# A change to a kernel

A Trainium2 kernel in raw Bass. Each change is traced through the code before it is run; then its result is given, and at the end why.

## The inputs

From the reference program:

~~~python
D_MODEL = 1024
BATCH = 1
SEQ = 256
DEPTH = 2
MEM_LEN = 256
EPS = 1e-6
D_FF = 2816
CONV_WIDTH = 3
CONV_CH = D_MODEL // 2
SWA_HEADS = 8
SWA_KV_HEADS = 2
SWA_HEAD_DIM = 64
WINDOW = 128
MOBA_HEADS = 8
MOBA_KV_HEADS = 4
MOBA_HEAD_DIM = D_MODEL // MOBA_HEADS
MOBA_BLOCK = 256
MOBA_TOPK = 3
MOBA_Q_CHUNK = 16
REL_BUCKETS = 32
REL_MAX_DIST = 128
REL_HEADS = SWA_HEADS
XA_HEADS = 4
XA_HEAD_DIM = 128
XA_W = XA_HEADS * XA_HEAD_DIM
N_EVEN = (DEPTH + 1) // 2
N_ODD = DEPTH // 2
SWA_Q_W = SWA_HEADS * SWA_HEAD_DIM
SWA_KV_W = SWA_KV_HEADS * SWA_HEAD_DIM
EVEN_IN = 3 * CONV_CH + SWA_Q_W + 2 * SWA_KV_W
EVEN_MIX = CONV_CH + SWA_Q_W
MOBA_Q_W = MOBA_HEADS * MOBA_HEAD_DIM
MOBA_KV_W = MOBA_KV_HEADS * MOBA_HEAD_DIM
ODD_IN = MOBA_Q_W + 2 * MOBA_KV_W
DEPTH_2 = 1
CHUNK = 64
D_PLE = 256
D_CONV = 512
CONV_WIDTH_2 = 31
N_HEADS_GLA = 4
D_GLA_K = 256
D_GLA_V = 512
HEAD_K = D_GLA_K // N_HEADS_GLA
HEAD_V = D_GLA_V // N_HEADS_GLA
GATE_RANK = 16
GATE_TAU = 16.0
def setup_inputs(seed=0):
    out = dict(first_inputs(seed))
    for name, value in second_inputs(seed + 1).items():
        if name != "x":
            out[name + "_2"] = value
    return out
def setup_inputs(seed=0):
    import zlib
    import numpy as np
    out = dict(_drawn_inputs(seed))
    spreads = {}
    factors = {'ffn1_norm': 3.516,
     'ev_sinks': 4.247,
     'xa_norm': 8.0,
     'mem_norm': 8.0,
     'ffn2_norm': 5.214,
     'conv_b_2': 3.878,
     'conv_ln_g_2': 3.096,
     'conv_ln_b_2': 8.0,
     'gate_b_2': 3.905,
     'gla_norm_2': 3.432,
     'ffn2_norm_2': 3.567,
     'ple_norm_2': 7.155}
    for name, (base, spread) in spreads.items():
        noise = np.random.default_rng([zlib.crc32(name.encode()), seed]).standard_normal(out[name].shape)
        drawn = base * np.exp(spread * noise) if base else spread * noise
        out[name] = __import__('jax').numpy.asarray(drawn.astype(out[name].dtype))
    for name, factor in factors.items():
        out[name] = (out[name] * factor).astype(out[name].dtype)
    return out
~~~

## The kernel

This version passes the check below. Parts that the changes do not touch are left out, as marked.

~~~python
from contextlib import ExitStack
import numpy as np
import concourse.bass as bass
from concourse import mybir
P = 128
T = 256
NT = T // P
D = 1024
KD = D // P
FF = 2816
UC = 256
NJ = FF // UC
# ... lines 13 to 20 left out
NAT_BEFORE_2 = 7 + 4 + 2 + 4
# ... lines 22 to 29 left out
ROWS, COLS, PAIRED, RANK, WIDE = "rows", "cols", "paired", "rank", "wide"
GATE_RANK = 16
CONV_TAPS = 31
CONV_GROUP = 32
CONV_STRIPS = P // CONV_GROUP
CONV_STEPS = 8
CONV_BANK = (0, 1, 2, 3)
GLU_WIDTH = 288
STRIP = 256 + CONV_STEPS - 1
SCORE_BANKS = ((6, 7), (0, 3))
OUT_BANKS = (6, 7)
F32 = mybir.dt.float32
F32R = mybir.dt.float32r
U32 = mybir.dt.uint32
ALU = mybir.AluOpType
ACT = mybir.ActivationFunctionType
AX = mybir.AxisListType
VECTORS, COL_OF, _at = [], {}, 0
for _input, _name, _n in (("ffn1_norm", "ffn1", 16), ("mem_norm", "mem", 8), ("mix_norm", "mix", 16),
# ... lines 49 to 55 stand in the diff
COL_OF["first_taps"] = _at
N_COLS = _at + 31
FIRST_COLS = 24
FIRST_ROWS = 16
def bucket_starts():
    d = np.arange(256)
    nf = np.maximum(d, 1).astype(np.float32)
    large = 16 + (np.log(nf / np.float32(16)) / np.float32(np.log(8.0)) * np.float32(16)).astype(np.int32)
    b = np.where(d < 16, d, np.minimum(large, 31))
# ... lines 65 to 72 left out
    def next(self, name, n=1):
        self.seen[name] += n
        self.eng.wait_ge(self.sems[name], self.seen[name])
    def skip(self, name, n):
        self.seen[name] += n
def build(nc, a, out):
# ... lines 79 to 153 left out
    with ExitStack() as ctx:
        def sb(name, shape, dt=F32):
            return ctx.enter_context(nc.sbuf_tensor(name, shape, dt))
        raw = sb("raw", [P, RAW, 2 * HALF])
        w_hi = sb("w_hi", [P, SPL, HALF], F32R)
        w_lo = sb("w_lo", [P, SPL, HALF], F32R)
        x = sb("x", [P, NT, D])
        xT = sb("xT", [P, KD, 2, T], F32R)
        xT_hi, xT_lo = xT[:, :, 0, :], xT[:, :, 1, :]
        yT_hi = sb("yT_hi", [P, KD, T], F32R)
        yT_lo = sb("yT_lo", [P, KD, T], F32R)
        memT_hi = sb("memT_hi", [P, KD, T], F32R)
        memT_lo = sb("memT_lo", [P, KD, T], F32R)
        hid_hi = sb("hid_hi", [P, 4, T], F32R)
        hid_lo = sb("hid_lo", [P, 4, T], F32R)
# ... lines 169 to 175 stand in the diff
        diag = sb("diag", [P, NT, P])
        scale_row = sb("scale_row", [P, T])
        small = sb("small", [P, 256])
        rank_w = sb("rank_w", [P, T])
        rank_x = sb("rank_x", [P, T])
        table = sb("table", [8, 32])
        spread = sb("spread", [8, 384])
        bank = ctx.enter_context(nc.psum_tensor("bank", [P, 8, 512], F32))
# ... lines 184 to 197 left out
        mem_in = arena[:, 8192:10240].rearrange("p (t d) -> p t d", t=NT)
        junk = arena[:, 0:1024]
        result = arena[:, 0:2048].rearrange("p (t d) -> p t d", t=NT)
# ... lines 201 to 208 left out
        v_sb = arena[:, 9216:10240].rearrange("p (t d) -> p t d", t=NT)
        mem_k = arena[:, 10240:11264].rearrange("p (h t) -> p h t", t=T)
        mem_v = arena[:, 11264:12288].rearrange("p (t d) -> p t d", t=NT)
        col_rows = arena[:, 2176:2560].rearrange("p (a c) -> p a c", a=3)
        swa_vT = arena[:, 8960:9216]
        swa_k, swa_v = k_sb[:, 0, :], arena[:, 9216:9472].rearrange("p (t d) -> p t d", t=NT)
# ... lines 215 to 219 left out
        PAD = CONV_TAPS - 1
# ... lines 221 to 225 left out
        g_v = arena[:, 4224:5248].rearrange("p (t d) -> p t d", t=NT)
        g_r = arena[:, 5248:6272].rearrange("p (t d) -> p t d", t=NT)
        g_z, g_l, g_cum = arena[:, 6272:6784], arena[:, 6784:7296], arena[:, 7296:7808]
        e_pos, e_neg, e_end = arena[:, 7808:8320], arena[:, 8320:8832], arena[:, 8832:9344]
        q_dec, q_neg = g_z, g_l
        k_neg, k_pos, k_end = arena[:, 9344:9856], arena[:, 9856:10368], arena[:, 10368:10880]
        k_nat = bias[:, 6:8, :].rearrange("p a c -> p (a c)")
        score = arena[:, 10880:11904].rearrange("p (h c) -> p h c", h=2)
        ones = arena[:, 11904:12032]
        ln_rstd = e_end[:, 0:T]
# ... lines 236 to 242 stand in the diff
        squares = arena[:, 7168:9216].rearrange("p (t d) -> p t d", t=NT)
        ple_gate = arena[:, 9216:11264].rearrange("p (t d) -> p t d", t=NT)
        groups_of_pair = 2 * CONV_STRIPS
        strips = [arena[:, at:at + groups_of_pair * STRIP].rearrange("p (g c) -> p g c", c=STRIP) for at in (7268, 2120)]
        def tap_weights(tile):
            m = (memT_lo if tile >= 2 else memT_hi)[:, :, :].rearrange("p k t -> p (k t)").bitcast(F32)
            return m[:, (tile % 2) * HALF:(tile % 2 + 1) * HALF].rearrange("p (j c) -> p j c", c=CONV_GROUP)
        spread_dram = nc.dram_tensor("spread_dram", [8, 384], F32).ap()
# ... lines 251 to 257 stand in the diff
            residual mean_sq mem_rstd_ready mem_normed diag_ready scale_psum scale_ready scaled xT_psum xT_hi_ready xT_lo_ready acc_ready
            gate_part_ready up_part_ready gate_summed up_summed gate_scaled up_scaled act_gate_ready hidden_ready hidden_hi_ready hidden_lo_ready
            q_ready proj_sb nat_sb vT_ready v_psum scores first_rows max_ready exp_ready probs_ready probT_psum probT_even probT_odd
            out_psum y_hi_ready y_lo_ready conv_v_ready conv_ready conv_tap dve_step act_step
            rank_psum decays gla_operands gla_scores score_ready kv_psum states_ready ln_ready
            k_nat_psum k_nat_ready glu_ready glu_stored first_strips_loaded second_strips_loaded conv_psum conv_evac o_square gated mean_psum var_in var_psum gate_ready gate_added with_gain first_guess pool_root ple_rstd_ready final_sq_ready final_rstd_ready act_result dve_result""".split()
        sem = {n: ctx.enter_context(nc.semaphore(n)) for n in names}
        raw_ready = [ctx.enter_context(nc.semaphore(f"raw_ready{i}")) for i in range(RAW)]
        block = ctx.enter_context(nc.Block())
        def d_bank(t, n):
# ... lines 268 to 294 left out
        def _(sp):
            def load(u, src, i=None):
# ... lines 297 to 314 left out
                if u == 0:
# ... lines 316 to 318 left out
                    for n in range(4):
                        part = slice(n * UC, (n + 1) * UC)
# ... lines 321 to 331 left out
            while u < len(units):
                if done < len(ffns) and u == ffns[done][0]:
# ... lines 334 to 340 left out
                    if u == 0:
                        sp.dma_start(mem_in[:, :, :], a["mem"][0].rearrange("(t p) d -> p t d", p=P))\
                            .then_inc(sem["mem_loaded"], 16)
                        sp.dma_start(sink, a["ev_sinks"].to_broadcast([P, 8])).then_inc(sem["sinks_loaded"], 16)
                        sp.dma_start(gain_row[:, :], a["final_norm"].rearrange("(a n) -> a n", a=1).to_broadcast([P, D]))\
# ... lines 346 to 364 left out
            for n in range(2):
                sp.wait_ge(sem["act_result"], n + 1)
                part = slice(n * 512, (n + 1) * 512)
                sp.dma_start(out_rows[:, 0, part], result[:, 0, part]).then_inc(sem["out_stored"], 16)
            sp.wait_ge(sem["dve_result"], 1)
            sp.dma_start(out_rows[:, 1, 512:D], result[:, 1, 512:D]).then_inc(sem["out_stored"], 16)
            sp.wait_ge(sem["out_stored"], 16 * 4)
        @block.gpsimd
        def _(pool):
# ... lines 374 to 381 left out
            with nc.allow_non_contiguous_dma(reason="1024 values by channel"):
                pool.dma_start(cols[:, FIRST_ROWS:FIRST_COLS], a["mem_norm"].rearrange("(k p) -> p k", p=P))\
# ... lines 384 to 386 left out
            for b in range(32):
                lo, hi = 256 - starts[b + 1], 256 - starts[b]
                last = pool.tensor_copy(spread[:, lo:hi], table[:, b:b + 1].to_broadcast([8, hi - lo]))
                last.then_inc(sem["spread_ready"], 1)
            pool.wait_ge(sem["spread_ready"], 32)
            pool.dma_start(spread_dram, spread[:, :]).then_inc(sem["spread_stored"], 16)
            pool.memset(col_rows[P - CONV_GROUP:P, 1, :], 0.0).then_inc(sem["rows_zero"], 1)
            for name, n, at in VECTORS[2:]:
                if name != "conv_w_2":
                    pool.dma_start(col_rows[at % P:at % P + n, at // P, :], rows_of_vector(a[name]))\
# ... lines 397 to 401 left out
            for r in range(CONV_STRIPS):
                taps = a["conv_w_2"][0, r * CONV_STEPS:min((r + 1) * CONV_STEPS, CONV_TAPS), :]
                n = taps.shape[0] * (4 * P // CONV_GROUP)
                pool.dma_start(col_rows[0:n, 1, r * CONV_GROUP:(r + 1) * CONV_GROUP],
                               taps.rearrange("j (s c) -> (j s) c", c=CONV_GROUP)).then_inc(sem["vectors_loaded"], 16)
            pool.wait_ge(sem["spread_stored"], 16)
            pool.dma_start(bass.AP(shift_dram.tensor, 0, [[8 * 512 + 1, P], [512, 8], [1, 384]]),
                           bass.AP(spread_dram.tensor, 0, [[0, P], [384, 8], [1, 384]])).then_inc(sem["spread_shifted"], 16)
            pool.wait_ge(sem["spread_shifted"], 16)
            by_distance = shift_dram[:, :, P - 1:P - 1 + T]
            pool.dma_start(bias[:, :, :], by_distance).then_inc(sem["bias_loaded"], 16)
            pool.wait_ge(sem["bias_loaded"], 16)
# ... lines 414 to 416 left out
            for n, m in enumerate((conv_c[:, 0, :], conv_u, conv_c[:, 1, :], conv_u, conv_b[:, 0, :], conv_b[:, 1, :])):
                pool.wait_ge(sem["nat_sb"], (1, 2, 4, 5, 6, 7)[n])
# ... lines 419 to 422 left out
            pool.dma_start(bias[:, :, :], by_distance).then_inc(sem["bias_loaded"], 16)
# ... lines 424 to 444 left out
            for half, m in enumerate((memT_hi, memT_lo)):
                m = m[:, :, :].rearrange("p k t -> p (k t)").bitcast(F32)
                for tile in range(1 - half, 2):
                    with pool.Fori(0, CONV_STEPS) as j:
                        for n in range(CONV_STRIPS):
                            tap = cols[:, bass.ds(16 * j + (w + 4 * (2 * half + tile) + n), 1)]
                            pool.tensor_tensor(m[:, bass.ds(j * (4 * g) + (tile * HALF + n * g), g)], one_of_group[:, :],
                                               tap.to_broadcast([P, g]), ALU.mult).then_inc(sem["tap_diags"], 1)
            pool.wait_ge(sem["scale_ready"], 8)
            for n in range(2):
                pool.wait_ge(sem["nat_sb"], NAT_BEFORE_2 + 1 + 2 * n)
# ... lines 456 to 479 left out
        def _(act):
            c = Counter(act, sem)
            v_next = [0]
            def split(i=None, v=None):
                v = v_next[0] if v is None else v
                if v >= n_half:
                    return
                slot = (v // 2) % RAW
                if v % 2 == 0:
                    need = landed[v // 2]
                    act.wait_ge(raw_ready[slot], need if i is None else need + 16 * LOOP_HALVES // 2 // RAW * i)
                if v >= SPL:
                    need = v - SPL + 1
                    act.wait_ge(sem["half_done"], need if i is None else need + LOOP_HALVES * i)
                src, hi, _ = raw_half(v)
                act.activation(hi, src, ACT.Copy).then_inc(sem["hi_ready"], 1)
                if i is None:
                    v_next[0] += 1
            def splits(n):
                for _ in range(n):
                    split()
# ... lines 501 to 528 left out
            def ffn_step(f, j, i=None, after_sums=None, after_hidden=None, after_low=None):
# ... lines 530 to 534 left out
                def gate_low():
                    act.wait_ge(sem["half_done"], plus(g_half + 2, LOOP_HALVES))
                    act.activation(gate_part[:, :, :], bank[:, 0:2, T:2 * T], ACT.Copy).then_inc(sem["gate_part_ready"], 1)
                def up_low():
                    act.wait_ge(sem["half_done"], plus(g_half + 4, LOOP_HALVES))
                    act.activation(up_part[:, :, :], bank[:, 2:4, T:2 * T], ACT.Copy).then_inc(sem["up_part_ready"], 1)
# ... lines 541 to 564 left out
                act.activation(hid_hi[:, 2 * jb:2 * jb + 2, :], hidden[:, jb, :].rearrange("p (s t) -> p s t", s=2),
                               ACT.Copy).then_inc(sem["hidden_hi_ready"], 1)
# ... lines 567 to 610 left out
            def evac(n, dst, b, func=ACT.Copy, src=None):
                act.wait_ge(sem["half_done"], n)
                src = bank[:, b, :] if src is None else src
                act.activation(dst, src, func).then_inc(sem["nat_sb"], 1)
            def evac_nat(n, dst, b, func=ACT.Copy):
# ... lines 616 to 618 left out
                last.then_inc(sem["nat_sb"], 1)
            def evac_rows(n, dst, b, scaled=True):
                for t in range(NT):
# ... lines 622 to 625 left out
                    act.activation(dst[:, t, :], bank[:, b + t, :], ACT.Copy, scale=rstd[:, t:t + 1] if scaled else 1.0)\
                        .then_inc(sem["nat_sb"], 1)
            def halves(m):
                return m.rearrange("p (s t) -> p s t", s=2)
            def evac_q(n, b):
                act.wait_ge(sem["half_done"], n)
                act.activation(q_sb[:, 2 * b:2 * b + 2, :], halves(bank[:, b, :]), ACT.Copy).then_inc(sem["q_ready"], 1)
            def softmax_exp(groups, sinks, from_psum=False):
                for g, (t, heads, nk) in enumerate(groups):
                    c.next("max_ready")
                    for n in range(len(heads)):
# ... lines 637 to 639 left out
                        last = act.activation(dst, src, ACT.Exp, bias=neg_max[:, m:m + 1],
                                              scale=q_scale[:, t:t + 1] if from_psum else 1.0,
# ... lines 642 to 647 left out
            def probT_copies(groups, which):
                for g in range(len(groups)):
                    c.next("probT_psum")
                    if g % 2 == which:
                        act.activation(probT[:, g, :], bank[:, PROBT_BANK[g], :], ACT.Copy)\
                            .then_inc(sem["probT_even"], 1)
            def y_hi(n_banks, dst):
                for n in range(n_banks):
                    c.next("out_psum")
                    d, s = dst(n)
                    act.activation(d, s, ACT.Copy).then_inc(sem["y_hi_ready"], 1)
# ... lines 659 to 661 left out
            for n in range(4):
                xT_his(COL_OF["ffn1"], xT_hi, ks=range(2 * n, 2 * n + 2))
# ... lines 664 to 668 left out
                last = act.activation(hi, src, ACT.Copy)
# ... lines 670 to 675 left out
            act.activation(hi, src, ACT.Copy).then_inc(sem["second_hi_ready"], 1)
            act.wait_ge(raw_ready[1], landed[1])
            src, hi, _ = both_halves(1, 4, KD)
            act.activation(hi, src, ACT.Copy).then_inc(sem["hi_ready"], 2)
            v_next[0] = 4
            def first_squares():
                split()
                for n in range(4):
                    act.wait_ge(sem[f"x{n}_loaded"], 16)
                for t in range(NT):
                    mean_square(t)
            ffn(after_low=first_squares)
            norm(COL_OF["mix"])
# ... lines 689 to 699 left out
            act.activation(swa_vT, bank[:, 5, 0:T], ACT.Copy).then_inc(sem["vT_ready"], 1)
            splits(1)
            c.next("v_psum")
            for t in range(NT):
                last = act.activation(swa_v[:, t, :], bank[:, 7, t * P:(t + 1) * P], ACT.Copy,
                                      scale=rstd[:, t:t + 1])
            last.then_inc(sem["nat_sb"], 1)
# ... lines 707 to 720 left out
            y_hi(4, lambda n: (yT_hi[:, 4 + 2 * (n % 2):6 + 2 * (n % 2), (n // 2) * P:(n // 2 + 1) * P],
                               bank[:, swa_y_bank(n // 2, n % 2), 0:T].rearrange("p (i q) -> p i q", i=2)))
            splits(2)
            for n in range(2):
                act.wait_ge(sem["conv_ready"], n + 1)
                act.activation(yT_hi[:, 2 * n:2 * n + 2, :], halves(conv_y[:, n, :]), ACT.Copy).then_inc(sem["y_hi_ready"], 1)
            splits(6)
            def cross(l):
                norm(COL_OF["xa"] + KD * l)
# ... lines 730 to 734 left out
                if l == 0:
                    for n in range(2):
                        evac(v + 6 + 2 * n, mem_k[:, 2 * n:2 * n + 2, :], 4 + n, src=halves(bank[:, 4 + n, :]))
# ... lines 738 to 744 left out
                y_hi(2, lambda n: (yT_hi[:, 2 * n:2 * n + 2, :], halves(bank[:, XA_BANK + n, :])))
                splits(4)
            cross(0)
            norm(COL_OF["ffn2"])
            ffn()
            norm(COL_OF["ffn1"] + KD)
            ffn()
            norm(COL_OF["mix"] + KD)
# ... lines 753 to 766 left out
            evac(v + 18, mem_k[:, 0:2, :], 6, src=halves(bank[:, 6, :]))
            splits(2)
            evac(v + 20, mem_k[:, 2:4, :], 7, src=halves(bank[:, 7, :]))
            probT_copies(MOBA_GROUPS, 0)
            y_hi(4, lambda n: (yT_hi[:, 4 * (n // 2):4 * (n // 2) + 4, (n % 2) * P:(n % 2 + 1) * P],
                               bank[:, y_bank(n % 2, n // 2), :].rearrange("p (i q) -> p i q", i=4)))
            splits(8)
            cross(1)
            norm(COL_OF["ffn2"] + KD)
            ffn()
            def second_squares():
                for t in range(NT):
                    c.next("residual", 2)
# ... lines 780 to 786 stand in the diff
            v = v_next[0] - LEAD
            splits(5)
            c.next("decays")
            act.activation(g_l, g_l, ACT.Exp).then_inc(sem["act_step"], 1)
            c.next("act_step")
            act.activation(g_l, g_l, ACT.Ln, bias=1.0).then_inc(sem["act_step"], 1)
            c.next("act_step")
            splits(1)
            c.next("decays")
            act.activation(e_pos, g_cum, ACT.Exp, scale=1.0 / 16)
            act.activation(e_neg, g_cum, ACT.Exp, scale=-1.0 / 16).then_inc(sem["act_step"], 1)
            c.next("act_step")
            c.next("decays")
            act.activation(e_end, e_end, ACT.Exp, scale=1.0 / 16)
            act.activation(decay, decay_in, ACT.Exp, scale=1.0 / 16).then_inc(sem["act_step"], 1)
            c.next("act_step")
            def glu_store(pair):
                act.wait_ge(sem["glu_ready"], pair + 1)
                rows = glu_dram.rearrange("(n p) c -> p n c", p=P)
                tiles = slice(2 * pair + 1 - pair, 2 * pair + 2)
                act.dma_start(rows[:, tiles, :], glu[:, tiles, :])\
                    .then_inc(sem["glu_stored"], 16)
            def strip_loads(pair, name):
                act.wait_ge(sem["glu_stored"], 16 * (pair + 1))
                first = 0 if pair else CONV_STRIPS
                for r in range(CONV_STRIPS):
                    at = (pair * groups_of_pair + first) * CONV_GROUP * GLU_WIDTH + r * CONV_STEPS
                    shifted = bass.AP(glu_dram.tensor, at, [[GLU_WIDTH, CONV_GROUP], [CONV_GROUP * GLU_WIDTH, groups_of_pair - first],
# ... lines 815 to 817 left out
            for n in range(2):
                evac(v + 8 + 4 * n, glu[:, 2 * n:2 * n + 2, PAD:PAD + T], 1 + 3 * n, src=halves(bank[:, 1 + 3 * n, :]))
# ... lines 820 to 824 left out
                act.activation(m, m, ACT.Sigmoid).then_inc(sem["nat_sb"], 1)
                splits(2)
            def conv_evac(tile):
                c.next("conv_psum")
                at = COL_OF["conv_b_2"] + tile
                act.activation(conv_acc[:, tile, :], bank[:, CONV_BANK[tile], 0:T], ACT.Identity,
                               bias=cols[:, at:at + 1]).then_inc(sem["conv_evac"], 1)
# ... lines 832 to 835 left out
            act.activation(k_nat, bank[:, 4, :], ACT.Copy).then_inc(sem["k_nat_ready"], 1)
# ... lines 837 to 839 left out
            evac_rows(v + 18, g_v, 1)
            evac_nat(v + 20, g_r[:, :, 0:T], 5, func=ACT.Silu)
            splits(2)
            c.next("out_psum")
            for h in range(2):
                act.activation(score[:, h, :], bank[:, OUT_BANKS[h], :], ACT.Square).then_inc(sem["o_square"], 1)
            conv_evac(1)
            conv_evac(2)
# ... lines 848 to 854 stand in the diff
            for pair in (slice(0, 2), slice(2, 4)):
                c.next("ln_ready")
                for n in range(pair.start, pair.stop):
                    g, b = COL_OF["ln_g_2"] + n, COL_OF["ln_b_2"] + n
                    last = act.activation(conv_acc[:, n, :], centred[:, n, :], ACT.Silu, scale=cols[:, g:g + 1],
                                          bias=cols[:, b:b + 1])
                last.then_inc(sem["act_step"], 1)
                c.next("act_step")
                act.activation(yT_hi[:, pair, :], conv_acc[:, pair, :], ACT.Copy).then_inc(sem["y_hi_ready"], 1)
            splits(4)
            act.dma_start(p_in[:, :, :], a["p_2"][0, 0].rearrange("(t p) c -> p t c", p=P)).then_inc(sem["p_loaded"], 16)
            norm(COL_OF["ffn2_2"])
            ffn()
            norm(COL_OF["ple_2"])
            splits(10)
            def gate(t, c0, c1):
                act.activation(ple_gate[:, t, c0:c1], bank[:, 2 * t + c0 // 512, c0 % 512:c0 % 512 + c1 - c0], ACT.Sigmoid,
                               scale=rstd[:, t:t + 1]).then_inc(sem["gate_ready"], 1)
            def square(t, c0, c1, part):
                act.wait_ge(sem["gate_added"], part + 1)
                act.activation(squares[:, t, c0:c1], x[:, t, c0:c1], ACT.Square, scale=1.0 / 32,
# ... lines 876 to 892 left out
            for part in (slice(0, 512), slice(512, D)):
                act.activation(result[:, 0, part], result[:, 0, part], ACT.Copy, scale=final_rstd[:, 0:1])\
# ... lines 895 to 897 left out
            act.activation(result[:, 1, 0:512], result[:, 1, 0:512], ACT.Copy, scale=final_rstd[:, 1:2])\
                .then_inc(sem["act_result"], 1)
            act.wait_ge(sem["act_result"], 3)
            act.dma_start(out_rows[:, 1, 0:512], result[:, 1, 0:512]).then_inc(sem["out_stored"], 16)
        @block.vector
        def _(dve):
            c = Counter(dve, sem)
            v_next = [0]
            def link(ins, name="dve_step"):
                ins.then_inc(sem[name], 1)
                c.next(name)
            def split(i=None, v=None):
                v = v_next[0] if v is None else v
                if v >= n_half:
                    return
                dve.wait_ge(sem["hi_ready"], v + 1 if i is None else v + 1 + LOOP_HALVES * i)
                src, hi, lo = raw_half(v)
                dve.tensor_tensor(lo, src, hi.bitcast(F32), ALU.subtract).then_inc(sem["lo_ready"], 1)
                if i is None:
                    v_next[0] += 1
            def splits(n):
                for _ in range(n):
                    split()
            def rsqrt(dst, src, tmp, tmp2, done="dve_step"):
                link(dve.tensor_scalar(src, src, EPS, None, ALU.add))
                link(dve.tensor_scalar(tmp.bitcast(U32), src.bitcast(U32), 1, None, ALU.logical_shift_right))
                link(dve.tensor_scalar(dst.bitcast(U32), tmp.bitcast(U32), -1.0, float(0x5F3759DF), ALU.mult, ALU.add))
                link(dve.tensor_tensor(tmp, dst, dst, ALU.mult))
                link(dve.tensor_tensor(tmp, tmp, src, ALU.mult))
                link(dve.scalar_tensor_tensor(tmp2, tmp, -10.0 / 3, tmp, ALU.add, ALU.mult))
                link(dve.tensor_scalar(tmp2, tmp2, 0.375, 1.875, ALU.mult, ALU.add))
# ... lines 929 to 931 left out
                link(dve.scalar_tensor_tensor(dst, tmp, 1.5, dst, ALU.add, ALU.mult), done)
# ... lines 933 to 935 left out
            def gain_of(gain, k):
                return both_gains[:, k:k + 1] if gain == "both" else cols[:, gain + k:gain + k + 1]
            def xT_los(gain, hi, lo, by_bank=False, ks=range(KD)):
                for k in ks:
# ... lines 940 to 946 left out
                    last = dve.scalar_tensor_tensor(lo[:, k, :], src, gain_of(gain, k),
                                                    hi[:, k, :].bitcast(F32), ALU.mult, ALU.subtract)
                    if not by_bank or k % 2:
                        last.then_inc(sem["xT_lo_ready"], 1)
            def norm(gain, scale, n_done, q_factor=None, n_splits=0, with_root=True):
                xT_los(gain, xT_hi, xT_lo, ks=range(4))
                dve.wait_ge(sem["half_done"], n_done)
                residual_part(1, 1, scale)
                splits(n_splits)
                xT_los(gain, xT_hi, xT_lo, ks=range(4, KD))
                split()
# ... lines 958 to 961 left out
            def diagonal():
                for t in range(NT):
                    last = dve.tensor_scalar(diag[:, t, :], ident[:, :], rstd[:, t:t + 1], None, ALU.mult)
                last.then_inc(sem["diag_ready"], 1)
            def first_norm():
                dve.wait_ge(sem["gain_loaded"], 16)
                for t in range(NT):
                    for n in range(2):
                        part = slice(n * 512, (n + 1) * 512)
# ... lines 971 to 980 left out
            def scaled(n, dst, b):
                dve.wait_ge(sem["half_done"], n)
                dve.tensor_tensor(dst, halves(bank[:, b, :]), scale_row[:, None, :].to_broadcast([P, 2, T]), ALU.mult)\
                    .then_inc(sem["proj_sb"], 1)
            def residual_part(t, n, scale):
                part = x[:, t, n * 512:(n + 1) * 512]
                dve.scalar_tensor_tensor(part, d_bank(t, n), scale, part, ALU.mult, ALU.add)\
                    .then_inc(sem["residual"], 1)
            def add_residual(scale, between=None):
                for t, n in ((0, 0), (1, 0), (0, 1)):
                    c.next("acc_ready")
                    residual_part(t, n, scale)
                    if between is not None and (t, n) == (0, 0):
                        between()
            def ffn_step(f, j, i=None, after_hidden=None, late=False, after_sum=None):
# ... lines 996 to 1002 left out
                def gate_sum():
                    dve.wait_ge(sem["gate_part_ready"], plus(f.j0 + j + 1, 2))
                    dve.tensor_tensor(gate, bank[:, 0:2, 0:T], gate_part[:, :, :], ALU.add).then_inc(sem["gate_summed"], 1)
                def up_sum():
                    dve.wait_ge(sem["up_part_ready"], plus(f.j0 + j + 1, 2))
                    dve.tensor_tensor(up, bank[:, 2:4, 0:T], up_part[:, :, :], ALU.add).then_inc(sem["up_summed"], 1)
# ... lines 1009 to 1089 left out
            def halves(m):
                return m.rearrange("p (s t) -> p s t", s=2)
# ... lines 1092 to 1134 left out
            def y_lo(n_banks, dst):
                for n in range(n_banks):
                    c.next("y_hi_ready")
                    lo, src, hi = dst(n)
                    dve.tensor_tensor(lo, src, hi.bitcast(F32), ALU.subtract).then_inc(sem["y_lo_ready"], 1)
# ... lines 1140 to 1142 left out
            def vector_columns():
                c.next("vectors_psum")
                link(dve.tensor_copy(cols[:, FIRST_COLS:N_COLS], bank[:, 0, FIRST_COLS:N_COLS]))
                g, final = COL_OF["ffn1_2"], COL_OF["final"]
# ... lines 1147 to 1163 left out
            dve.tensor_tensor(lo, src, hi.bitcast(F32), ALU.subtract).then_inc(sem["second_lo_ready"], 1)
            dve.wait_ge(sem["hi_ready"], 4)
            src, hi, lo = both_halves(1, 4, KD)
            dve.tensor_tensor(lo, src, hi.bitcast(F32), ALU.subtract).then_inc(sem["lo_ready"], 2)
# ... lines 1168 to 1235 left out
            def cross(l, end):
# ... lines 1237 to 1245 left out
                y_lo(2, lambda n: (yT_lo[:, 2 * n:2 * n + 2, :], halves(bank[:, XA_BANK + n, :]),
                                   yT_hi[:, 2 * n:2 * n + 2, :]))
                v = v_next[0] - LEAD
                splits(3)
                add_residual(1.0, between=split)
                return v + 5
            end = cross(0, end)
            norm(COL_OF["ffn2"], scale=1.0, n_done=end)
            diagonal()
            end = ffn()
            norm(COL_OF["ffn1"] + KD, scale=0.5, n_done=end)
            diagonal()
            end = ffn()
            norm(COL_OF["mix"] + KD, scale=0.5, n_done=end, q_factor=128.0 ** -0.5)
# ... lines 1260 to 1267 left out
            dve.wait_ge(sem["bias_loaded"], 32)
# ... lines 1269 to 1283 left out
            y_lo(4, lambda n: (yT_lo[:, 4 * (n // 2):4 * (n // 2) + 4, (n % 2) * P:(n % 2 + 1) * P],
                               bank[:, y_bank(n % 2, n // 2), :].rearrange("p (i q) -> p i q", i=4),
                               yT_hi[:, 4 * (n // 2):4 * (n // 2) + 4, (n % 2) * P:(n % 2 + 1) * P]))
            v = v_next[0] - LEAD
            splits(7)
            add_residual(1.0, between=split)
            end = cross(1, v + 9)
            norm(COL_OF["ffn2"] + KD, scale=1.0, n_done=end)
            diagonal()
            end = ffn()
            norm("both", scale=0.5, n_done=end)
            end = ffn(late=True)
            norm(COL_OF["mix_2"], scale=0.5, n_done=end)
# ... lines 1297 to 1302 left out
            scaled(v + 4, halves(g_q), 1)
# ... lines 1304 to 1308 left out
            for i in range(2):
                g = COL_OF["gate_b_2"] + i
                link(dve.tensor_scalar(g_z[:, i * T:(i + 1) * T], bank[:, 7, i * T:(i + 1) * T], cols[:, g:g + 1],
                                       None, ALU.add))
            link(dve.scalar_tensor_tensor(g_l, g_z, -1.0, g_z, ALU.mult, ALU.min), "decays")
            split()
            c.next("act_step", 2)
            link(dve.scalar_tensor_tensor(g_z, g_z, 0.0, g_l, ALU.min, ALU.subtract))
            dve.tensor_tensor_scan(g_cum[:, 0:T], reset, g_z[:, 0:T], 0.0, ALU.mult, ALU.add)
            link(dve.tensor_tensor_scan(g_cum[:, T:2 * T], reset, g_z[:, T:2 * T], 0.0, ALU.mult, ALU.add), "decays")
            chunks = g_cum.rearrange("p (n c) -> p n c", c=64)
            link(dve.tensor_copy(decay_in, chunks[:, :, 63]))
            link(dve.tensor_tensor(e_end.rearrange("p (n c) -> p n c", c=64), decay_in[:, :, None].to_broadcast([P, 8, 64]),
                                   chunks, ALU.subtract), "decays")
            split()
            P1 = PROJ_BEFORE_2
            scaled(v + 6, halves(g_k), 3)
# ... lines 1326 to 1336 left out
            def glu_product(n):
                dve.wait_ge(sem["nat_sb"], NAT_BEFORE_2 + 2 + 2 * n)
                dve.wait_ge(sem["scaled"], 6 + n + 1)
                s = slice(2 * n, 2 * n + 2)
                link(dve.tensor_tensor(glu[:, s, PAD:PAD + T], glu[:, s, PAD:PAD + T], sig_b[:, s, :], ALU.mult),
                     "glu_ready")
            w, at = COL_OF["first_taps"], COL_OF["conv_b_2"]
            def taps(lo, hi):
                for j in range(lo, hi):
                    if j == 0:
                        link(dve.tensor_scalar(conv_acc[:, 0, :], glu[:, 0, 0:T], cols[:, w:w + 1], cols[:, at:at + 1],
                                               ALU.mult, ALU.add), "conv_tap")
                    else:
                        link(dve.scalar_tensor_tensor(conv_acc[:, 0, :], glu[:, 0, j:j + T], cols[:, w + j:w + j + 1],
                                                      conv_acc[:, 0, :], ALU.mult, ALU.add), "conv_tap")
# ... lines 1352 to 1356 left out
            for m, banks in zip((low_mask, up_mask), SCORE_BANKS):
                for h in range(2):
                    dst = score[:, h, :].rearrange("p (n t) -> p n t", n=4)
                    mask = m.bitcast(U32)[:, None, :].to_broadcast([P, 4, P])
# ... lines 1361 to 1363 left out
            taps(0, 10)
            splits(2)
            taps(10, 13)
            c.next("kv_psum")
            link(dve.tensor_copy(state[:, 0, :], bank[:, 6, 0:T]))
            for i in range(2):
                s = slice(i * P, (i + 1) * P)
                link(dve.scalar_tensor_tensor(state[:, 1, s], state[:, 0, s], decay[:, 4 * i + 1:4 * i + 2],
                                              bank[:, 7, s], ALU.mult, ALU.add))
            for i in range(2):
                s = slice(i * P, (i + 1) * P)
                last = dve.scalar_tensor_tensor(state[:, 2, s], state[:, 1, s], decay[:, 4 * i + 2:4 * i + 3],
# ... lines 1376 to 1389 stand in the diff
                                       AX.X, ALU.add))
            link(dve.tensor_scalar(o_ms, o_ms, 1.0 / P, None, ALU.mult))
            rsqrt(o_rstd, o_ms, small[:, 200:208], small[:, 220:228])
            dve.wait_ge(sem["conv_psum"], 1)
            by_head = o_nat.rearrange("p t (i h d) -> p h t i d", i=2, h=2)
            for h in range(2):
# ... lines 1396 to 1413 stand in the diff
            link(dve.tensor_scalar(u.bitcast(U32), square.bitcast(U32), 1, None, ALU.logical_shift_right))
            link(dve.tensor_scalar(y.bitcast(U32), u.bitcast(U32), -1.0, float(0x5F3759DF), ALU.mult, ALU.add))
            link(dve.tensor_tensor(u, y, y, ALU.mult))
            link(dve.tensor_tensor(u, u, square, ALU.mult))
            link(dve.scalar_tensor_tensor(u, u, -10.0 / 3, u, ALU.add, ALU.mult))
            link(dve.scalar_tensor_tensor(y, u, 5.0, y, ALU.add, ALU.mult))
            link(dve.tensor_tensor(u, y, y, ALU.mult))
            link(dve.tensor_tensor(u, u, square, ALU.mult))
            link(dve.scalar_tensor_tensor(ln_rstd, u, -64.0 / 3, y, ALU.add, ALU.mult))
            pairs = (slice(0, 2), slice(2, 4))
            for pair in pairs:
                dve.scalar_tensor_tensor(centred[:, pair, :], centred[:, pair, :], -ROOT_SCALE,
                                         ln_rstd[:, None, :].to_broadcast([P, 2, T]), ALU.mult, ALU.mult)\
                    .then_inc(sem["ln_ready"], 1)
            split()
            y_lo(2, lambda n: (yT_lo[:, pairs[n], :], conv_acc[:, pairs[n], :], yT_hi[:, pairs[n], :]))
            splits(5)
            add_residual(1.0, between=split)
            norm(COL_OF["ffn2_2"], scale=1.0, n_done=v + 30)
            diagonal()
            end = ffn()
            norm(COL_OF["ple_2"], scale=0.5, n_done=end, with_root=False)
# ... lines 1436 to 1440 left out
            def gated(t, c0, c1, part):
                gate = ple_gate[:, t, c0:c1]
                dve.wait_ge(sem["gate_ready"], part + 1)
                link(dve.tensor_tensor(gate, gate, d_bank(t, c0 // 512)[:, c0 % 512:c0 % 512 + c1 - c0], ALU.mult))
                dve.tensor_tensor(x[:, t, c0:c1], x[:, t, c0:c1], gate, ALU.add).then_inc(sem["gate_added"], 1)
# ... lines 1446 to 1449 left out
            def root(base, last):
                square, y, u = (final_tmp[:, n:n + 1] for n in (1, 2, 3))
                link(dve.tensor_scalar(square, last, base, None, ALU.add))
                link(dve.tensor_scalar(u.bitcast(U32), square.bitcast(U32), 1, None, ALU.logical_shift_right))
                link(dve.tensor_scalar(y.bitcast(U32), u.bitcast(U32), -1.0, float(0x5F3759DF), ALU.mult, ALU.add))
                link(dve.scalar_tensor_tensor(u, y, square, y, ALU.mult, ALU.mult))
                link(dve.scalar_tensor_tensor(u, u, -10.0 / 3, u, ALU.add, ALU.mult))
                link(dve.scalar_tensor_tensor(y, u, 5.0, y, ALU.add, ALU.mult))
                link(dve.scalar_tensor_tensor(u, y, square, y, ALU.mult, ALU.mult))
                link(dve.scalar_tensor_tensor(final_rstd[:, 1:2], u, -64.0 / 3, y, ALU.add, ALU.mult),
# ... lines 1460 to 1467 left out
            link(dve.scalar_tensor_tensor(square, final_sq[:, 0:1], EPS, final_sq[:, 1:2], ALU.add, ALU.add))
            link(dve.tensor_scalar(u.bitcast(U32), square.bitcast(U32), 1, None, ALU.logical_shift_right))
            dve.tensor_scalar(y.bitcast(U32), u.bitcast(U32), -1.0, float(0x5F3759DF), ALU.mult, ALU.add)\
# ... lines 1471 to 1476 left out
            link(dve.scalar_tensor_tensor(base, final_sq[:, 2:3], EPS, final_sq[:, 3:4], ALU.add, ALU.add))
# ... lines 1478 to 1483 left out
        def _(pe):
# ... lines 1485 to 1497 left out
            X, Y, MEM, HID = (xT_hi, xT_lo), (yT_hi, yT_lo), (memT_hi, memT_lo), (hid_hi, hid_lo)
# ... lines 1499 to 1515 left out
            def two_units(before_last=None):
                vs = [take() for _ in range(4)]
# ... lines 1518 to 1539 left out
            def take():
                v_next[0] += 1
                return v_next[0] - 1
            def col_unit(b, xs):
                for f in range(2):
                    transposed(take(), bank[:, b, f * T:(f + 1) * T], xs)
            def nat_unit(b, xs):
                v = take()
                split_ready(take(), None)
                slot = v % SPL
                for t in range(NT):
# ... lines 1551 to 1567 left out
            def row_half(v, out_of, ys, tile, start, stop, i=None, before_second=None):
                split_ready(v, i)
                for t in range(NT):
                    if t == 1 and before_second is not None:
                        before_second()
                    for n in range(2):
                        last = products(out_of(t, n), tuple(m[:, tile, t * P:(t + 1) * P] for m in ys),
                                        w_cols(v, n, 512), start, stop)
                last.then_inc(sem["half_done"], 1)
# ... lines 1577 to 1709 left out
            def values(groups, v_of, out_of, last_of):
                for g, (t, heads, nk) in enumerate(groups):
                    c.next("probT_odd" if g % 2 else "probT_even")
                    for n, h in enumerate(heads):
# ... lines 1714 to 1717 left out
                        if (t, h) in last_of:
                            last.then_inc(sem["out_psum"], 1)
# ... lines 1720 to 1727 left out
            def memory(part):
# ... lines 1729 to 1731 left out
                for k in range(4 * part, 4 * part + 4):
                    for t in range(NT):
                        at = (k % 2) * T + t * P
# ... lines 1735 to 1737 left out
            def transpose_p():
                pe.wait_ge(sem["p_loaded"], 16)
# ... lines 1740 to 1743 left out
                last.then_inc(sem["out_psum"], 1)
# ... lines 1745 to 1839 left out
            for b in (6, 7):
                c.next("nat_sb")
# ... lines 1842 to 1846 left out
            c.next("y_lo_ready", 2)
            for tile in range(4):
                row_half(take(), d_bank, Y, tile, tile == 0, False)
            c.next("y_lo_ready", 2)
            for tile in (4, 5):
                row_half(take(), d_bank, Y, tile, False, False)
            last_rows(take(), Y, 6)
            take()
# ... lines 1855 to 1857 left out
            rank_v = (take(), take())
            q_v = (take(), take())
# ... lines 1860 to 1879 left out
            transposed(take(), bank[:, 3, 0:T], X)
            scale_broadcast(7)
            transposed(take(), bank[:, 3, T:2 * T], X)
# ... lines 1883 to 1894 left out
            for banks, (k, q) in zip(SCORE_BANKS, ((k_neg, q_dec), (k_pos, q_neg))):
                c.next("gla_operands")
                for tt in range(NT):
                    for i in range(2):
                        at = (2 * tt + i) * P
                        for h in range(2):
                            last = pe.matmul(bank[:, banks[h], at:at + P], tile_at(k, i, tt, h), tile_at(q, i, tt, h),
# ... lines 1902 to 1904 left out
            c.next("nat_sb", 3)
            for tt in range(NT):
# ... lines 1907 to 1925 left out
            c.next("nat_sb", 3)
            c.next("k_nat_ready")
            for ch in (0, 2, 1):
                tt, r = ch // 2, ch % 2
                for h in range(2):
                    for i in range(2):
                        head = 2 * i + h
                        at = (2 * tt + i) * P if r == 0 else i * P
                        last = pe.matmul(bank[64 * h:64 * h + 64, 6 + r, at:at + P],
                                         k_nat[64 * r:64 * r + 64, (2 * tt + i) * P + 64 * h:(2 * tt + i) * P + 64 * h + 64],
                                         g_v[64 * r:64 * r + 64, tt, head * P:(head + 1) * P], start=True, stop=True)
# ... lines 1937 to 1940 left out
            for tt in range(NT):
                for i in range(2):
                    at = (2 * tt + i) * P
                    for h in range(2):
                        head = 2 * i + h
                        pe.matmul(bank[:, OUT_BANKS[h], at:at + P], score[:, h, at:at + P],
                                  g_v[:, tt, head * P:(head + 1) * P], start=at == 0, stop=False, skip_group_check=True)
            for tt, chunks in ((1, (2, 3)), (0, (1,))):
                for i in range(2):
                    at = (2 * tt + i) * P
                    for ch in chunks:
                        r = ch % 2
                        for h in range(2):
                            last = pe.matmul(bank[64 * r:64 * r + 64, OUT_BANKS[h], at:at + P],
# ... lines 1955 to 1957 left out
            last.then_inc(sem["out_psum"], 1)
# ... lines 1959 to 1963 left out
            for head in range(4):
                for tt in range(NT):
                    at = (head % 2) * T + tt * P
                    last = pe.transpose(bank[:, OUT_BANKS[head // 2], at:at + P], o_nat[:, tt, head * P:(head + 1) * P],
                                        ident[:, :])
                if head % 2:
                    last.then_inc(sem["out_psum"], 1)
            c.next("conv_evac", 3)
            for n in (1, 2, 3, 0):
                if n == 0:
                    pe.wait_ge(sem["conv_tap"], CONV_TAPS)
                last = pe.matmul(bank[:, 1, 0:T], ones, conv_acc[:, n, :], start=n == 1, stop=n == 0)
# ... lines 1976 to 1985 stand in the diff
            c.next("y_lo_ready")
            for tile in (0, 1):
                row_half(take(), d_bank, Y, tile, False, False)
            c.next("y_lo_ready")
            last_rows(take(), Y, 2)
            take()
            ffn(first_up=transpose_p)
            def gate_bank(t, n):
                return bank[:, 2 * t + n, :]
            for tile in range(4):
                v = take()
                split_ready(v, None)
                for t in range(NT):
# ... lines 1999 to 2007 left out
            for tile in range(2):
                row_half(take(), d_bank, Y, tile, tile == 0, tile == 1)
            vs = [take() for _ in range(4)]
            split_ready(vs[-1], None)
            for t in range(NT):
# ... lines 2013 to 2034 left out
~~~

## The check

Each version is built for the chip and then run in the instruction-level simulator with its race detector on. The run must end, and the outputs must be finite and agree with the reference within bounds. A version can fail by a data race, a semaphore race, a deadlock, NaN or inf, wrong values, a read of memory that it has not written, or a refusal by the build. The simulator fills memory that was never written with NaN and refuses most reads of bytes that still belong to an earlier tile.

## Change 1, to the kernel above

~~~diff
--- before.py
+++ after.py
@@ -49,7 +49,8 @@
                           ("xa_norm", "xa", 16), ("ffn2_norm", "ffn2", 16), ("ffn1_norm_2", "ffn1_2", 8),
                           ("mix_norm_2", "mix_2", 8), ("ffn2_norm_2", "ffn2_2", 8), ("ple_norm_2", "ple_2", 8),
                           ("ev_conv_w", "conv_w", 12), ("conv_b_2", "conv_b_2", 4), ("conv_ln_g_2", "ln_g_2", 4),
-                          ("conv_ln_b_2", "ln_b_2", 4), ("conv_w_2", "conv_w_2", 128), ("gate_b_2", "gate_b_2", 2), ("final_norm", "final", 8)):
+                          ("conv_ln_b_2", "ln_b_2", 4), ("conv_w_2", "conv_w_2", 128), ("gate_b_2", "gate_b_2", 2), ("final_norm", "final", 8),
+                          ("gla_norm_2", "gla_2", 4)):
     VECTORS.append((_input, _n, _at))
     COL_OF[_name] = _at
     _at += _n
@@ -169,7 +170,7 @@
         arena = sb("arena", [P, 12288])
         bias = sb("bias", [P, 8, T])
         gain_row = sb("gain_row", [P, D])
-        cols = sb("cols", [P, 300])
+        cols = sb("cols", [P, 304])
         ident = sb("ident", [P, P])
         unit_sq = sb("unit_sq", [P, P])
         one_of_group = sb("one_of_group", [P, CONV_GROUP])
@@ -236,7 +237,6 @@
         low_mask, up_mask = arena[:, 12032:12160], arena[:, 12160:12288]
         state = bias[:, 0:3, :]
         reset = bias[:, 3, :]
-        gla_gain = bias[:, 4:6, :].rearrange("p a c -> p (a c)")
         sq_c = arena[:, 0:1024].rearrange("p (n c) -> p n c", n=4)
         o_nat = arena[:, 9344:10368].rearrange("p (t d) -> p t d", t=NT)
         p_in = arena[:, 6144:6656].rearrange("p (t c) -> p t c", t=NT)
@@ -251,7 +251,7 @@
         shift_dram = nc.dram_tensor("shift_dram", [P, 8, 512], F32).ap()
         glu_dram = nc.dram_tensor("glu_dram", [4 * P, GLU_WIDTH], F32).ap()
         names = """vectors_loaded first_gains_loaded mem_gain_loaded first_gains_psum x0_loaded x1_loaded x2_loaded x3_loaded first0_loaded first1_loaded first2_loaded second_part_loaded first_hi_ready first_lo_ready second_hi_ready second_lo_ready mem_loaded table_loaded sinks_loaded gain_loaded rank_loaded
-            p_loaded gla_gain_loaded spread_stored spread_shifted bias_loaded out_stored
+            p_loaded spread_stored spread_shifted bias_loaded out_stored
             pool_const spread_ready bias_masked gla_const rank_zero rows_zero tap_diags
             vectors_psum cols_ready
             hi_ready lo_ready half_done
@@ -780,7 +780,6 @@
                     mean_square(t)
                 act.dma_start(gain_row[:, :], a["final_norm_2"].rearrange("(a n) -> a n", a=1).to_broadcast([P, D]))\
                     .then_inc(sem["gain_loaded"], 16)
-                act.dma_start(gla_gain, a["gla_norm_2"].to_broadcast([P, 512])).then_inc(sem["gla_gain_loaded"], 16)
             norm("both")
             ffn(second_squares)
             norm(COL_OF["mix_2"])
@@ -848,7 +847,13 @@
             evac_nat(v + 22, g_r[:, :, T:2 * T], 4, func=ACT.Silu)
             splits(2)
             conv_evac(3)
-            y_hi(2, lambda n: (yT_hi[:, 4 + 2 * n:6 + 2 * n, :], halves(bank[:, OUT_BANKS[n], :])))
+            for n in range(2):
+                c.next("out_psum")
+                for i in range(2):
+                    head = 2 * n + i
+                    at = COL_OF["gla_2"] + head
+                    act.activation(yT_hi[:, 4 + head, :], bank[:, OUT_BANKS[n], i * T:(i + 1) * T], ACT.Copy,
+                                   scale=cols[:, at:at + 1]).then_inc(sem["y_hi_ready"], 1)
             c.next("var_in")
             act.activation(sq_c[:, :, :], centred[:, :, :], ACT.Square).then_inc(sem["var_in"], 1)
             splits(3)
@@ -1376,14 +1381,7 @@
                                                 bank[:, 6, T + i * P:T + (i + 1) * P], ALU.mult, ALU.add)
             last.then_inc(sem["states_ready"], 1)
             splits(2)
-            dve.wait_ge(sem["gla_gain_loaded"], 16)
-            def gate_gain(n):
-                dve.wait_ge(sem["nat_sb"], NAT_BEFORE_2 + 7 + n)
-                part = slice(n * T, (n + 1) * T)
-                link(dve.tensor_tensor(g_r[:, :, part], g_r[:, :, part],
-                                       gla_gain[:, None, part].to_broadcast([P, NT, T]), ALU.mult))
-            gate_gain(0)
-            taps(13, 21)
+            taps(13, 22)
             c.next("o_square", 2)
             for h in range(2):
                 link(dve.tensor_reduce(o_ms[:, 4 * h:4 * h + 4], score[:, h, :].rearrange("p (n t) -> p n t", n=4),
@@ -1396,18 +1394,25 @@
                 src = bank[:, OUT_BANKS[h], :].rearrange("p (t i d) -> p t i d", t=2, i=2)
                 rs = o_rstd[:, 4 * h:4 * h + 4].rearrange("p (t i) -> p t i", t=2)[:, :, :, None]
                 link(dve.tensor_tensor(by_head[:, h], src, rs.to_broadcast([P, 2, 2, P]), ALU.mult))
-            taps(21, 26)
-            gate_gain(1)
+            taps(22, 25)
             for n in range(2):
+                dve.wait_ge(sem["nat_sb"], NAT_BEFORE_2 + 7 + n)
                 part = o_nat[:, :, n * T:(n + 1) * T]
                 dve.tensor_tensor(part, part, g_r[:, :, n * T:(n + 1) * T], ALU.mult).then_inc(sem["gated"], 1)
-            taps(26, CONV_TAPS)
-            y_lo(2, lambda n: (yT_lo[:, 4 + 2 * n:6 + 2 * n, :], halves(bank[:, OUT_BANKS[n], :]),
-                               yT_hi[:, 4 + 2 * n:6 + 2 * n, :]))
+            taps(25, CONV_TAPS)
+            for head in range(4):
+                c.next("y_hi_ready")
+                at = COL_OF["gla_2"] + head
+                dve.scalar_tensor_tensor(yT_lo[:, 4 + head, :], bank[:, OUT_BANKS[head // 2], head % 2 * T:(head % 2 + 1) * T],
+                                         cols[:, at:at + 1], yT_hi[:, 4 + head, :].bitcast(F32), ALU.mult, ALU.subtract)\
+                    .then_inc(sem["y_lo_ready"], 1)
             c.next("mean_psum")
             dve.tensor_tensor(centred[:, :, :], conv_acc[:, :, :], bank[:, 1, None, 0:T].to_broadcast([P, 4, T]),
                               ALU.subtract).then_inc(sem["var_in"], 1)
-            splits(2)
+            split()
+            c.next("var_in", 2)
+            dve.tensor_tensor(sq_c[:, 0:2, :], sq_c[:, 0:2, :], sq_c[:, 2:4, :], ALU.add).then_inc(sem["var_in"], 1)
+            split()
             c.next("var_psum")
             square, y, u = k_end[:, 0:T], k_end[:, T:2 * T], e_end[:, T:2 * T]
             link(dve.tensor_scalar(square, bank[:, 2, 0:T], EPS, None, ALU.add))
@@ -1976,10 +1981,10 @@
             last.then_inc(sem["mean_psum"], 1)
             c.next("nat_sb", 2)
             c.next("y_lo_ready")
-            row_half(take(), d_bank, Y, 4, True, False, before_second=lambda: c.next("y_lo_ready"))
-            c.next("var_in", 2)
-            for n in range(4):
-                last = pe.matmul(bank[:, 2, 0:T], ones, sq_c[:, n, :], start=n == 0, stop=n == 3)
+            row_half(take(), d_bank, Y, 4, True, False, before_second=lambda: c.next("y_lo_ready", 3))
+            c.next("var_in", 3)
+            for n in range(2):
+                last = pe.matmul(bank[:, 2, 0:T], ones, sq_c[:, n, :], start=n == 0, stop=n == 1)
             last.then_inc(sem["var_psum"], 1)
             for tile in (5, 6, 7):
                 row_half(take(), d_bank, Y, tile, False, False)
~~~

### Trace

1. The diff, hunk by hunk.
- `VECTORS` gains `("gla_norm_2", "gla_2", 4)`.
- `cols` grows from 300 to 304.
- The view `gla_gain` (bias rows 4:6), its DMA and the semaphore `gla_gain_loaded` go.
- ACT: the two activations of `y_hi(2, ...)` become four activations scaled by a `cols` column, each incrementing `y_hi_ready`.
- DVE: `gate_gain` goes, and the taps are redistributed.
- DVE: the GLA low part becomes four `scalar_tensor_tensor`, and an in-place add on `sq_c` is inserted between two splits.
- PE: `before_second` takes 3 of `y_lo_ready`, `var_in` takes 3, and there are two variance matmuls.

2. Column indices. The counts sum to 16, 24, 40, 56, 72, 80, 88, 96, 104, 116, 120, 124, 128, 256, 258, 266, then 270. So `gla_2` = 266, `first_taps` = 270 and `N_COLS` = 301. The old width of 300 would be too short, and 304 covers it. In `col_rows`, 266 gives row 10, block 2, four rows, which crosses no block boundary. `conv_w_2` stays at 128.

3. Who writes columns 266:270? The loop `for name, n, at in VECTORS[2:]` loads the new rows, and `cols[:, FIRST_COLS:N_COLS]` is copied from bank 0 (301 of 512 columns). The old `to_broadcast([P, 512])` implies 512 values, hence four rows of 128, like `conv_b_2`. The `vectors_loaded` wait, the transposes of block 2 and the load of `first_taps` are in left-out lines, so whether the wait follows the list length cannot be read. The `cols` copy is linked on DVE. ACT already reads neighbouring `cols` entries such as `ln_g_2` in this phase.

4. Is the arithmetic the same? The gain was per output channel, applied to `g_r` before the product with `o_nat`. After the transpose, `bank[:, OUT_BANKS[head // 2], (head % 2) * T + tt * P]` has channel on the partition. ACT uses head = 2n+i, source `i*T:(i+1)*T`, destination tile 4+head; DVE uses the same bank, half and column, then subtracts the high part. Head 0 gives bank 6 0:256, head 2 gives bank 7 0:256, head 3 gives bank 7 256:512. The gain commutes. A `[P,1]` scale with `ACT.Copy` is already used in `evac_rows`; DVE has one PSUM tensor and one SBUF tensor, which is legal.

5. Waits lost with `gate_gain`. It waited for `nat_sb` at `NAT_BEFORE_2 + 7 + n`; the product loop now holds that same wait. Counts after the base: glu evacuation and sigmoid 4, `evac_rows` 2 (6), first `g_r` 7, second `g_r` 8. The right half is waited for each n. The gain DMA wait loses its only reader. The products still follow the linked `by_head` writes.

6. Taps: 0–10, 10–13, 13–22, 22–25, 25–31 cover all 31 once, so PE's `conv_tap >= CONV_TAPS` is met.

7. `y_hi_ready`/`y_lo_ready`. ACT gives 4 here and 2 later; DVE takes 4 single waits, then `y_lo(2)`. DVE gives 4; PE takes 1, then 3, then 1 and 1 for the later pair. These balance. Tile 4 needs only head 0, and tiles 5–7 follow all four.

8. Does PE overwrite bank 6 or 7 early? The first wait now frees only head 0, so bank 6 still has head 1 to be read. The t=0 products go to `d_bank(0, n)`, whose body is left out. FFN uses banks 0:4 for gate and up, and `gate_bank` is `2 * t + n`, so accumulators in 4 to 7 with t=0 in 4 and 5 are plausible. Banks 4 and 5 were released by `nat_sb`. For t=1 the full wait covers all reads of 6 and 7. With another mapping, t=0 could hit bank 6; the page does not settle it.

9. Can ACT and DVE read one bank together? After head 0's increment, DVE may read bank 6 0:256 while ACT reads bank 6 256:512. Nothing orders these two reads. The Trainium skill's PSUM page says that two engines in one bank and quadrant collide, reads against reads included. Previously `y_hi` covered a whole bank before DVE began. On the likely timing DVE still has six linked taps after `gated`, while ACT runs four 256-column activations, so overlap is unlikely but unordered. The bytes differ and both are reads, so no value depends on order unless the check counts bank use by readers. This stays a real risk.

10. Variance. `var_in`: DVE `centred` gives 1; ACT waits 1, squares, gives 2; DVE waits 2, adds `sq_c[:, 2:4]` into `sq_c[:, 0:2]`, gives 3; PE waits 3. Each increment is ordered after the previous one, so no wait has two possible sources. The add writes exactly its first input and has both inputs in SBUF from partition 0. The two matmuls sum (0+2) and (1+3), start at n=0, stop at n=1. The total is that of four squares.

11. Does the split before the add close a cycle? PE's variance matmul now waits for DVE's split k, which needs ACT's hi k. The ACT tail from the squares is 3+4 splits, the DVE tail 2+1+5+1 = 9, and they reach about the same end, so ACT has issued hi k already. ACT's slot wait for k is about v+LEAD+21-SPL+1, while PE has finished tile 4, v+23. A lead no larger than the slot count fits; both constants are left out. ACT's squares wait only for `var_in` 1, given before DVE's split. PE's mean matmul waits for no `y_lo_ready`, so `mean_psum` arrives as well.

12. Weighing. Values, counts and wait order close on the printed lines. The riskiest new access is the half-bank hand-over on banks 6 and 7. Against PE's t=1 writes it is closed by `c.next("y_lo_ready", 3)`; against ACT's read of the other half it is not closed, though both are reads. If a failure comes, it would be reported as a bank conflict or a race there. A pass is forecast as the likelier result.

Verdict before the run: it passes the check (chance of passing: 70 in 100).

### Result

The version failed with a data race.

~~~text
PsumBankConflict: PSUM bank conflict (core 0): DVE READ(bank) and the earlier Activation READ(bank) both use PSUM bank 6, partitions 0-31, and nothing orders them: the earlier instruction is Activation instruction #918 and engine DVE is only synchronized with Activation instructions through #917.
Prior Instruction I-2672 : ACT Activation out=[dt.float32r@yT_hi_set+1280:[[2048, 128], [1, 256]]] in=[dt.float32@bank_set+3328:[[4096, 128], [1, 256]], 0, dt.float32@cols_set+267:[[304, 128], [1, 1]], 0] func=ActivationFunctionType.Copy  update:S[y_hi_ready]++1
Current Instruction I-5215 : DVE TensorScalarPtr wait:S[y_hi_ready]>=15 out=[dt.float32r@yT_lo_set+1024:[[2048, 128], [1, 256]]] in=[dt.float32@bank_set+3072:[[4096, 128], [1, 256]], dt.float32@cols_set+266:[[304, 128], [1, 1]], dt.float32@yT_hi_set+1024:[[2048, 128], [1, 256]]] op0=AluOpType.mult reverse0=False op1=AluOpType.subtract reverse1=False apply_transpose=False is_tensor_scalar_addr=False is_scalar_tensor_tensor=True is_tensor_tensor_scan=False negate_second_output=False  update:S[y_lo_ready]++1
~~~

## Trying a fix

Step 9 found it: DVE I-5215 (head 0) waits for `y_hi_ready` 15, while Activation I-2672 (#918, head 1) reads bank 6 unordered. DVE must take two counts per bank. Step 8's question gets the same per-bank cure: PE takes two, then two.

~~~diff
--- before.py
+++ after.py
@@ -1402,5 +1402,6 @@
             taps(25, CONV_TAPS)
             for head in range(4):
-                c.next("y_hi_ready")
+                if head % 2 == 0:
+                    c.next("y_hi_ready", 2)
                 at = COL_OF["gla_2"] + head
                 dve.scalar_tensor_tensor(yT_lo[:, 4 + head, :], bank[:, OUT_BANKS[head // 2], head % 2 * T:(head % 2 + 1) * T],
@@ -1981,6 +1982,6 @@
             last.then_inc(sem["mean_psum"], 1)
             c.next("nat_sb", 2)
-            c.next("y_lo_ready")
-            row_half(take(), d_bank, Y, 4, True, False, before_second=lambda: c.next("y_lo_ready", 3))
+            c.next("y_lo_ready", 2)
+            row_half(take(), d_bank, Y, 4, True, False, before_second=lambda: c.next("y_lo_ready", 2))
             c.next("var_in", 3)
             for n in range(2):
~~~

DVE now reads bank 6 after both Activation reads of it, and bank 7 likewise. The totals stay four on both semaphores. PE starts tile 4 only when bank 6 is fully read, and its t=1 products only when bank 7 is. Neither longer wait depends on PE work that comes later. The remaining risk is a fault behind this one, in the inserted `sq_c` add or in left-out lines that load the gain columns. Chance of passing: 84 in 100.

The patched version passed the check.

The run confirms that the order now given is accepted; the patched version was not run on a chip. The DVE hunk cures the reported pair. The PE hunk answers no message and guesses at the left-out body of `d_bank`. If t=0 uses banks 4 and 5, it adds more order than needed. Given up are DVE's start on head 0 beside ACT's head 1, and tile 4's start after head 0 alone.

## Why change 1 failed

The rule that decides the case is on the Trainium skill's PSUM page: two engines in one bank and quadrant at once collide, reads against reads included, and disjoint columns do not help. Before the change, `y_hi(2, ...)` made one activation and one increment for each whole bank, so DVE could not enter a bank that ACT was still reading.

A chip can be harmed: by that page an overlap raises `PSUM_COLLISION`, and colliding readers mostly get wrong data. The six taps after `gated` hold DVE back, but nothing forbids the overlap: if ACT is the later engine, the increment of head 0 lets DVE into bank 6 while ACT goes on to head 1.

The trace in hindsight. Step 9 found the missing order and the rule for reads against reads. It then set the rule aside with "no value depends on order unless the check counts bank use by readers". The check's description lists a data race as a failure without naming bank conflicts, but the result shows that two unordered reads of one PSUM bank are reported as one. Its "overlap is unlikely" rests on no printed timing. So a certain missing order should have decided the verdict; step 12 kept it only as a risk and forecast a pass, and its claim that the wait order closes on the printed lines is false for bank 6.

Step 8 considered bank 6 only for PE overwrites, and its mapping of banks 4 to 7 stays likely: the patched version makes PE wait for all of bank 6, so its pass does not settle the mapping. Step 11 rests its bound on the unprinted values of `LEAD` and `SPL`; the patched version keeps that split order and ran to its end, so no cycle stopped it. The column arithmetic of step 2 is confirmed by the message: columns 266 and 267, row width 304.

To carry over. When a change splits one PSUM evacuation into several with an increment each, check that each access by the other engine is ordered, before or after, against every piece in the same bank and quadrant, even where both engines only read and their columns differ.
